# A change to a kernel

A Trainium2 kernel in raw Bass. Each change is traced through the code before it is run; then its result is given, and at the end why.

## The inputs

From the reference program:

~~~python
D_MODEL = 1024
BATCH = 1
SEQ = 1024
DEPTH = 1
GRID_W = 64
CTX_LEN = 256
N_MOD = 6
D_MIX = D_MODEL
D_REC = D_MIX // 2
REC_HEADS = 8
REC_HEAD_DIM = D_REC // REC_HEADS
CONV_W = 4
LRU_C = 8.0
D_POOL = D_MIX // 4
POOL_WINDOWS = (2, 4, 8, 16)
POOL_GROUP = D_POOL // len(POOL_WINDOWS)
D_FOUR = D_MIX - D_REC - D_POOL
FOUR_HEADS = 4
FOUR_HEAD_DIM = D_FOUR // FOUR_HEADS
D_IN = 2 * D_REC + D_POOL + D_FOUR
N_GROUPS = 4
EXPERTS_PER_GROUP = 4
N_EXPERTS = N_GROUPS * EXPERTS_PER_GROUP
TOP_K_EXPERT = 2
D_EXPERT = 512
EPS = 1e-6
kernel_name = 'hybrid_rglru_pool_fourier_hmoe_dit'
~~~

The reference program's inputs, by name, type and shape:

~~~text
x: float32 [1, 1024, 1024]
c: float32 [1, 1024]
ctx: float32 [1, 256, 1024]
c_ctx: float32 [1024]
mod_w: float32 [1, 1024, 6144]
mod_b: float32 [1, 6144]
norm_mix_g: float32 [1, 1024]
norm_ffn_g: float32 [1, 1024]
w_in: float32 [1, 1024, 1536]
conv_w: float32 [1, 4, 512]
conv_b: float32 [1, 512]
rec_gate_a_w: float32 [1, 2, 8, 64, 64]
rec_gate_a_b: float32 [1, 2, 512]
rec_gate_x_w: float32 [1, 2, 8, 64, 64]
rec_gate_x_b: float32 [1, 2, 512]
rec_lambda: float32 [1, 2, 512]
pool_w: float32 [1, 4, 64, 64]
pool_scale: float32 [1, 256]
fourier_w: float32 [1, 4, 64, 64]
w_out: float32 [1, 1024, 1024]
router_group_w: float32 [1, 1024, 4]
router_group_b: float32 [1, 4]
router_expert_w: float32 [1, 1024, 16]
router_expert_b: float32 [1, 16]
expert_w_gate: float32 [1, 16, 1024, 512]
expert_w_up: float32 [1, 16, 1024, 512]
expert_w_down: float32 [1, 16, 512, 1024]
final_norm_g: float32 [1024]
~~~

## The kernel

This version passes the check below. Parts that the changes do not touch are left out, as marked.

~~~python
from contextlib import ExitStack
import numpy as np
import concourse.bass as bass
from concourse import mybir
F32 = mybir.dt.float32
F32R = mybir.dt.float32r
BF16 = mybir.dt.bfloat16
I32 = mybir.dt.int32
ALU = mybir.AluOpType
ACT = mybir.ActivationFunctionType
AX = mybir.AxisListType
P = 128
D = 1024
KD = D // P
SEQ = 1024
NT = SEQ // P
CTX = 256
NC_ = CTX // P
ROWS, COLS = 16, 64
D_REC, D_POOL, D_FOUR = 512, 256, 256
D_IN = 2 * D_REC + D_POOL + D_FOUR
NI = D_REC // P
TOT = CTX + SEQ
HALF = 512
# ... lines 25 to 32 left out
NS = MAXT + 3
CO = {}
# ... lines 35 to 48 left out
def constants():
# ... lines 50 to 79 left out
    q = HALF // 2
    even, odd = np.arange(0, HALF, 2), np.arange(1, HALF, 2)
    dft = np.zeros((HALF + 1, HALF))
    dft[0:q] = np.concatenate([np.cos(turn(even, np.arange(q + 1))), np.sin(turn(even, np.arange(1, q)))], axis=1)
    dft[q:HALF] = np.concatenate([np.cos(turn(odd, np.arange(q))), np.sin(turn(odd, np.arange(1, q + 1)))], axis=1)
    dft[HALF, 0:q + 1] = 1.0 - 2.0 * (np.arange(q + 1) % 2)
    return c, dft.astype(np.float32)
def build(nc, x, c, ctx, c_ctx, mod_w, mod_b, norm_mix_g, norm_ffn_g, w_in, conv_w, conv_b, gate_a_w, gate_a_b,
          gate_x_w, gate_x_b, lam, pool_w, pool_scale, fourier_w, w_out, rg_w, rg_b, re_w, re_b, wg, wu, wd,
          final_g, consts, dft, out):
# ... lines 90 to 93 left out
    with es:
# ... lines 95 to 97 left out
        def at(name, shape, dt, off):
            size = int(np.prod(shape[1:])) * (2 if dt == BF16 else 4)
            assert base + off + size <= end, (name, base + off + size - end)
            free_at[0] = max(free_at[0], off + size)
            return nc.alloc_sbuf_tensor_at(name, list(shape), dt, offset=base + off)
        cursor = [0]
        def keep(name, shape, dt=F32):
            off = cursor[0]
            size = int(np.prod(shape[1:])) * (2 if dt == BF16 else 4)
            cursor[0] += (size + 31) // 32 * 32
            return at(name, shape, dt, off)
        def sem(name):
            return es.enter_context(nc.semaphore(name))
        bank = [es.enter_context(nc.psum_tensor(f"bank{i}", [P, HALF], F32)) for i in range(8)]
# ... lines 112 to 117 stand in the diff
        sh_mix = keep("sh_mix", [P, KD, 2])
        silu_c = keep("silu_c", [P, 2, KD])
        rw = keep("rw", [P, KD, NG + NE])
# ... lines 121 to 127 left out
        PHASE = cursor[0]
        def K(name):
            return cst[:, CO[name][0]:CO[name][1]]
        ident, ones = K("ident"), K("ones")
        def V(name, i=None):
            a, b = PV[name]
            return pv[:, a:b] if i is None else pv[:, a + i:a + i + 1]
# ... lines 135 to 148 stand in the diff
        y_hi = at("y_hi", [P, NT, KD, P], F32R, rec0 + 32768)
        w_lo = at("w_lo", [P, KD, D], F32R, PHASE)
        y_lo = at("y_lo", [P, NT, KD, P], F32R, PHASE + 32768)
# ... lines 152 to 155 left out
        U = [at(f"U{d}", [P, TOT], F32, o + 5120 * d) for d in range(2)]; o += 10240
        ZPL = TOT + 6
        zpad = at("zpad", [P, ZPL], F32, o)
# ... lines 159 to 164 stand in the diff
        C1 = at("C1", [P, ROWS, COLS + 16], F32, o + 8192)
        zfold = [at(f"zfold{m}", [P, 2, 2, 256], F32, o + 2016 + 4096 * m) for m in range(2)]
        Vf = at("Vf", [P, 2, 4, 2, P], F32, o + 2016 + 8192); o += 16384
        ctxt = at("ctxt", [P, NC_, D], F32, rec0 + 35840)
        dtab = at("dtab", [P, 4, HALF], F32, rec0 + 4096)
        mwide = [mring[:, q].rearrange("p k n -> p (k n)").rearrange("p (a n) -> p a n", n=D) for q in range(2)]
        mfirst = mwide + [at(f"mfirst{n}", [P, 2, D], F32, PHASE + 8192 * (n - 2))[:] for n in range(2, 6)] + \
# ... lines 172 to 175 left out
        dalt = at("dalt", [1, HALF], F32, rec0 + 14336)
        bdg = at("bdg", [P, 4, NI, P], F32, o); o += 8192
# ... lines 178 to 180 left out
        wfb = at("wfb", [P, 2, P], F32, o); o += 1024
        csw = [cst[:, CO["cos64"][0]:CO["sin64"][1]], wfb[:].rearrange("p m n -> p (m n)")]
        wpb = at("wpb", [P, 2, P], F32, o)
        vmid = at("vmid", [1, 2, P], F32, o); o += 1024
        lamw = at("lamw", [P, 6, 2 * NI], F32, o); o += 192
        hb_ = at("hb_", [P, 4, NI], F32, o); o += 64
# ... lines 187 to 195 left out
        o = PHASE
        Y0, H0 = PHASE + 32768, rec0 + 32768
        raw_gu = [at(f"raw_gu{j}", [P, 2 * D], F32, (Y0, H0)[j % 2] + 24576 * (j // 2)) for j in range(KE)]
        GU = [(Y0 + 8192, H0 + 8192), (Y0 + 16384, H0 + 16384), (PHASE, PHASE + 8192), (PHASE + 16384, PHASE + 24576)]
        gu = [[at(f"gu{j}_{n}", [P, 2 * D], F32R, GU[j][n]) for n in range(2)] for j in range(KE)]
        dn = [[at(f"dn{j}_{n}", [P, D], F32R, PHASE + 73728 + 8192 * j + 4096 * n) for n in range(2)] for j in range(KE)]
# ... lines 202 to 205 left out
        ysc = at("ysc", [P, 2, D], F32, PHASE + 65536)
        oh = at("oh", [P, 2 * NT, P], BF16, PHASE + 65536)
        oh0 = at("oh0", [P, NT, P], BF16, PHASE + 65536 + 4096)
        o = H0 + 32768 + 8544
        sg = at("sg", [P, HALF], F32, o); o += 2048
# ... lines 211 to 250 left out
        s_prow = sem("constants_and_parameters_in")
        s_x = [sem(f"x_in{n}") for n in range(3)]
# ... lines 253 to 259 left out
        s_mod = [sem(f"modw_in{n}") for n in range(4)]
        s_modu = sem("first_modw_used")
        s_modp = sem("late_modw_used_by_pe")
        s_win = [sem(f"win_in{n}") for n in range(3)]
# ... lines 264 to 270 left out
        s_sph, s_spl, s_scr = sem("split_hi"), sem("split_lo"), sem("ffn_scale_ready")
# ... lines 272 to 281 left out
        s_z = sem("z_ready")
# ... lines 283 to 291 left out
        s_gth = sem("gelu_tanh")
        s_gel = sem("gelu_ready")
        s_pd = sem("pool_diff")
# ... lines 295 to 305 left out
        s_mst = sem("mod_row_stored")
# ... lines 307 to 363 left out
        s_tpv = sem("h_ready_vector")
# ... lines 365 to 370 left out
        s_fm = sem("final_mean")
        s_fr = sem("final_root")
        s_fo = sem("final_row")
# ... lines 374 to 380 stand in the diff
        UNITS = [(ct, part) for part in (0, 1) for ct in COLT[0:2]]
        UNITS += [(ct, part) for ct in COLT[2:] for part in ((("c",) if ct[0] == "x" else ()) + (0, 1))]
        UNIT = {u: n for n, u in enumerate(UNITS)}
        GPARTS = [(CTX, HALF), (CTX + HALF, HALF), (0, CTX)]
        GUNITS = [(i, d, g, q) for i in range(NI) for d in range(2) for g in range(2) for q in range(3)]
        NMC = 6 * D // 256
        MORD = (0, 1, 2, 5, 3, 4)
        mod_fill = lambda n: 2 + (n - 2 * MCH) // 2 + 1
        XPARTS = (range(0, 4), range(4, 8), range(8, 10))
        def turned(n):
            return bank[n if n < KD else 4 + n % 4][:, 0:HALF if n < 2 * KD else CTX]
        MCH = D // 256
# ... lines 393 to 396 left out
        def _(sp):
            xv = x[0].rearrange("(t p) d -> p t d", p=P)
            mv = mod_w[0].rearrange("(k p) n -> p k n", p=P)
            def load_mod(n):
                if n < 2 * MCH + 2:
                    sp.wait_ge(s_modu, 4)
                else:
# ... lines 404 to 420 stand in the diff
            sp.dma_start(ctxt[:], ctx[0].rearrange("(t p) d -> p t d", p=P)).then_inc(s_x[2], 16)
            sp.wait_ge(s_z0, 4)
            for d in range(2):
# ... lines 424 to 427 left out
            for h in range(2):
                sp.dma_start(wfb[64 * h:64 * h + 64, :, 64 * h:64 * h + 64],
# ... lines 430 to 436 left out
            everywhere = lambda a: a.partition_broadcast(P).rearrange("p a n -> p (a n)")
            def store_row(i):
                sp.wait_ge(s_mrow, i + 1)
                sp.dma_start(mod_d[i].rearrange("(c n) -> c n", c=4), mquart[0:P:32, i, :]).then_inc(s_mst, 16)
            def spread_row(i):
# ... lines 442 to 461 stand in the diff
            sp.dma_start(dalt[:], dft[HALF:HALF + 1]).then_inc(s_dalt, 16)
            sp.dma_start(dtab[:], dft[0:HALF].rearrange("(k p) n -> p k n", p=P)).then_inc(s_dft, 16)
            sp.dma_start(xr[0][:], xv[:, 0]).then_inc(s_xr[0], 16)
            for h in range(2):
# ... lines 466 to 471 stand in the diff
            x1v = x1_d[0:SEQ].rearrange("(t p) d -> p t d", p=P)
            xnv = xn_d.rearrange("(t p) d -> p t d", p=P)
            def load_gate_up(e, j):
                for g, w in enumerate((wg, wu)):
                    sp.dma_start(raw_gu[j][:, g * D:(g + 1) * D].rearrange("p (k n) -> p k n", n=HALF),
# ... lines 477 to 480 left out
            for t in range(NT):
# ... lines 482 to 491 left out
                if t + NX < NT:
                    sp.wait_ge(s_x1d[t % NX], 16 * (t // NX + 1))
                    sp.wait_ge(s_t2, 2 * t + 2)
                    sp.dma_start(xr[t % NX][:], xv[:, t + NX]).then_inc(s_xr[t % NX], 16)
# ... lines 496 to 538 left out
        def _(pool):
# ... lines 540 to 542 left out
            pool.memset(wfb[:], 0.0).then_inc(s_z0, 1)
            pool.memset(wpb[:], 0.0).then_inc(s_z0, 1)
            pool.wait_ge(s_prow, 16 * (len(PV) + 1))
            pool.tensor_copy(tri_b[:], K("tri")).then_inc(s_tri, 1)
            pool.tensor_copy(ones_b[:], ones).then_inc(s_tri, 1)
            pool.tensor_copy(tokb[:, 0:2 * NT], K("tok128")).then_inc(s_tri, 1)
            pool.tensor_copy(tokb[:, 2 * NT:], K("tokp")).then_inc(s_tri, 1)
            chain = [0]
            def link(ins):
                chain[0] += 1
                ins.then_inc(s_pc, 1)
# ... lines 554 to 556 left out
            for m in range(2):
                z = yT[:, :, 4 + m, :]
                pool.wait_ge(s_zu, UNIT[(("p", m), 1)] + 1)
                if m == 1:
                    pool.wait_ge(s_pd, 1)
# ... lines 562 to 587 left out
                pool.tensor_tensor(z4, C0[:, :, 0:COLS].rearrange("p (t r) c -> p t r c", r=2), z4,
                                   ALU.subtract).then_inc(s_pd, 1)
# ... lines 590 to 649 left out
        def _(pe):
            pe.wait_ge(s_prow, 16 * (len(PV) + 1))
            pe.transpose(bank[7][:, 0:NPV], prow[0:NPV, :], ident[0:NPV, 0:NPV]).then_inc(s_pvp, 1)
            pe.wait_ge(s_silu, 1)
            def first_mod(n):
                m, q = n // MCH, n % MCH
                pe.wait_ge(s_mod[n // 2], 32)
                for kk in range(2):
                    k = 2 * q + kk
                    for c4 in range(4):
                        mm = pe.matmul(bank[6 + m][32 * c4:32 * c4 + 32, 0:256],
                                       silu_q[:, k].rearrange("p r g -> p (r g)"),
                                       mfirst[n][:, kk, 256 * c4:256 * c4 + 256], start=k == 0, stop=k == KD - 1)
                mm.then_inc(s_modu, 1)
            def turn_in(n):
                if KD - 2 <= n < KD:
                    pe.wait_ge(s_scsh, 1)
                if n >= KD:
                    pe.wait_ge(s_tpa if n % 2 == 0 else s_tpv, (n - 4) // 2 + 1)
                part, k = n // KD, n % KD
                for t in range(4 if part < 2 else NC_):
                    src = xt[:, 4 * part + t] if part < 2 else ctxt[:, t]
                    mm = pe.transpose(turned(n)[:, t * P:(t + 1) * P], src[:, k * P:(k + 1) * P], ident)
                mm.then_inc(s_tpe, 1)
            def mod_columns(m):
                pe.wait_ge(s_mcol, m + 1)
                for j in range(2):
                    mm = pe.matmul(bank[6][:, 256 + 8 * (2 * m + j):256 + 8 * (2 * m + j + 1)],
# ... lines 678 to 689 stand in the diff
            def z_unit(n, part, steps=range(KD)):
                ct = COLT[n]
                u = UNIT[(ct, part)]
                if 0 in steps:
# ... lines 694 to 704 stand in the diff
                    mm.then_inc(s_z, 1)
            def z_tile(n):
                for part in ((("c",) if COLT[n][0] == "x" else ()) + (0, 1)):
                    z_unit(n, part)
            turn_in(KD - 2)
            turn_in(KD - 1)
            z_unit(0, 0)
            z_unit(1, 0, range(0, 4))
# ... lines 713 to 715 left out
            z_unit(1, 0, range(4, KD))
            for n in range(KD + 4, 2 * KD):
                turn_in(n)
            z_unit(0, 1)
# ... lines 720 to 722 left out
            z_unit(1, 1, range(0, 4))
            for n in range(2 * KD + 4, 3 * KD):
                turn_in(n)
            z_unit(1, 1, range(4, KD))
            pe.wait_ge(s_tpa, 3 * KD // 2)
            pe.wait_ge(s_tpv, 3 * KD // 2)
            pe.wait_ge(s_bd, 16 * 12)
# ... lines 730 to 736 stand in the diff
                if d == 0:
                    pe.wait_ge(s_conv, i + 1)
                for g in range(2):
                    for q, (a, w) in enumerate(GPARTS):
                        n = GUNITS.index((i, d, g, q))
                        if n >= 3:
# ... lines 743 to 761 stand in the diff
                            mm = pe.matmul(bank[7][32 * c4:32 * c4 + 1, h * P:(h + 1) * P], ident[0:NPV, r:r + 1],
                                           prow[0:NPV, :], start=False, stop=h == 1)
                    mm.then_inc(s_mprod, 1)
            def pool_products():
                pe.wait_ge(s_pd, 2)
# ... lines 767 to 777 left out
            def middle_row(m):
                pe.wait_ge(s_zu, UNIT[(("f", m), 1)] + 1)
                pe.matmul(bank[5][0:1, m * P:(m + 1) * P], (zf0, zf1)[m][:, HALF:HALF + 1], csw[m][:, 0:P], start=True,
                          stop=True).then_inc(s_vm, 1)
            def feature_product(m):
                pe.wait_ge(s_fold, m + 1)
                for j in range(2):
                    u = NU + 2 * m + j
                    pe.wait_ge(s_zu, u - 3)
                    for i in range(2):
                        for g in range(2):
                            a = (2 * i + g) * P
                            mm = pe.matmul(bank[u % 4][:, a:a + P], zfold[m][:, g, j, i * P:(i + 1) * P],
                                           csw[m][:, g * P:(g + 1) * P], start=True, stop=True)
                    mm.then_inc(s_z, 1)
            def token_transform(m):
# ... lines 794 to 798 left out
                    b, w = FB[m][i // 2], 257 - i // 2
                    pe.matmul(b[:, 0:w], Vf[:, m, i, 0], dtab[:, i, 0:w], start=i % 2 == 0, stop=False)
                    pe.matmul(b[:, w:], Vf[:, m, i, 1], dtab[:, i, w:], start=False, stop=i == 3)
# ... lines 802 to 817 stand in the diff
                else:
                    z_unit(10, 0, range(0, 4))
                gates(i, 1)
            z_unit(10, 0, range(4, KD))
            z_unit(10, 1)
            pool_products()
            middle_row(0)
            z_tile(11)
            feature_product(0)
            pe.wait_ge(s_scr, 1)
# ... lines 828 to 840 left out
            def out_half(t, h, steps=range(KD)):
# ... lines 842 to 846 left out
                for k in steps:
                    if u == 0:
                        pe.wait_ge(s_spl, 1 + max(SPLIT.index(("w", k)), SPLIT.index(("y", k))))
                    cols, b = slice(h * HALF, (h + 1) * HALF), bank[(u + 2) % 4]
# ... lines 851 to 863 left out
            def logits(t, h):
# ... lines 865 to 867 left out
                for c4 in range(4):
                    mm = pe.matmul(bank[6][32 * c4:32 * c4 + 32, 0:P], rw2[:, 4 * h + c4, :], h2[:, 4 * h + c4, :],
# ... lines 870 to 872 left out
            def logit_sum(t):
# ... lines 874 to 876 left out
                pe.matmul(bank[7][:, 0:NG + NE], lgq[:], K("four"), start=True, stop=True).then_inc(s_lgp, 1)
# ... lines 878 to 938 left out
            def gate_up(E, par, j):
# ... lines 940 to 942 left out
                for g, kk in order:
                    k, a = 2 * j + kk, g * D + kk * HALF
                    w_hi, w_lo = gu[j][0][:, a:a + HALF], gu[j][1][:, a:a + HALF]
# ... lines 946 to 957 left out
            def down(s, E, j):
# ... lines 959 to 962 left out
                for h in range(2):
                    w_hi = dn[j][0][:, h * HALF:(h + 1) * HALF]
                    w_lo = dn[j][1][:, h * HALF:(h + 1) * HALF]
# ... lines 966 to 997 left out
            for j in range(KE):
                down(W - 1, NE - 1, j)
# ... lines 1000 to 1006 stand in the diff
                     ("convw", conv_w[0].rearrange("k (i q) -> (k i) q", q=P)), ("convb", rows(conv_b[0])),
# ... lines 1008 to 1017 stand in the diff
            A_(lamw[:, 1], lamw[:, 0], ACT.Exp, scale=-1.0).then_inc(s_lame, 1)
            def squares(b):
                act.wait_ge(s_x[b], 16)
                for t in XPARTS[b]:
                    src = xt[:, t] if t < NT else ctxt[:, t - NT]
                    if t >= 2:
                        act.wait_ge(s_ss, t - 1)
                    A_(AA[t % 2][:, 0:D], src, ACT.Square, accum_out=stat[:, t:t + 1]).then_inc(s_ss, 1)
                act.wait_ge(s_ms, b + 1)
                cols = stat[:, XPARTS[b][0]:XPARTS[b][-1] + 1]
                A_(cols, cols, ACT.Sqrt).then_inc(s_sq, 1)
            def h_units(part):
                for n in range(part * KD, (part + 1) * KD, 2):
                    k, g = n % KD, part // 2
                    dst = hTc[:, k, :] if part == 2 else hT[:, part, k, :]
                    act.wait_ge(s_tpe, n + 1)
                    A_(dst, turned(n), ACT.Identity, scale=sc_mix[:, k, g:g + 1],
                       bias=sh_mix[:, k, g:g + 1]).then_inc(s_tpa, 1)
            squares(0)
            act.wait_ge(s_modu, MCH)
            A_(mquart[:, 0], bank[6][:, 0:256], ACT.Copy).then_inc(s_mcol, 1)
# ... lines 1039 to 1044 left out
            def take_p(m, part):
                u = UNIT[(("p", m), part)]
                act.wait_ge(s_z, u + 1)
                A_(yT[:, 4 * part:4 * part + 4, 4 + m, :], bank[u % 4][:].rearrange("p (t n) -> p t n", n=P),
                   ACT.Copy).then_inc(s_zu, 1)
            for part in (0, 1):
                take_p(0, part)
# ... lines 1052 to 1058 stand in the diff
                    act.wait_ge(s_z0, 4)
                else:
                    act.wait_ge(s_conv, i)
                if i >= 2:
                    act.wait_ge(s_y, i - 1)
                for part in parts:
                    u = UNIT[(("x", i), part)]
                    act.wait_ge(s_z, u + 1)
                    w = CTX if part == "c" else HALF
                    zo = 2 if part == "c" else CTX + 5 + part * HALF
                    uo = 0 if part == "c" else CTX + part * HALF
# ... lines 1070 to 1081 stand in the diff
                    A_(gt[:, part * HALF:(part + 1) * HALF], bank[u % 4][:], ACT.Square).then_inc(s_zu, 1)
            def gelu_tanh(i):
                act.wait_ge(s_gp, i + 1)
                A_(gt[:], gt[:], ACT.Tanh, scale=GELU_C).then_inc(s_gth, 1)
            def take_f(m, part):
                u = UNIT[(("f", m), part)]
                act.wait_ge(s_z, u + 1)
                A_((zf0, zf1)[m][:, part * HALF:(part + 1) * HALF], bank[u % 4][:], ACT.Copy).then_inc(s_zu, 1)
            def rec_gates(i):
                if i >= 1:
                    act.wait_ge(s_y, i)
                else:
                    act.wait_ge(s_lamc, 1)
                for d in range(2):
                    for g in range(2):
                        for q, (a, w) in enumerate(GPARTS):
                            n = GUNITS.index((i, d, g, q))
                            act.wait_ge(s_g, n + 1)
                            A_((RH, IH)[g][d][:, a:a + w], bank[4 + n % 3][:, 0:w], ACT.Tanh, scale=0.5,
                               bias=hb_[:, 2 * d + g, i:i + 1]).then_inc(s_gu, 1)
                    act.wait_ge(s_gu, GUNITS.index((i, d, 1, 2)) + 1)
                    A_(AA[d][:], RH[d][:], ACT.Exp, scale=lamw[:, 5, d * NI + i:d * NI + i + 1],
                       bias=lamw[:, 5, d * NI + i:d * NI + i + 1])
                    A_(RH[d][:], RH[d][:], ACT.Tanh, scale=lamw[:, 4, d * NI + i:d * NI + i + 1],
                       bias=lamw[:, 4, d * NI + i:d * NI + i + 1]).then_inc(s_ra, 1)
            def rec_root(i):
                for d in range(2):
                    act.wait_ge(s_rm, 2 * i + d + 1)
                    A_(RH[d][:], RH[d][:], ACT.Sqrt, scale=0.25).then_inc(s_rr, 1)
# ... lines 1111 to 1129 stand in the diff
                act.wait_ge(s_vm, m + 1)
                A_(vmid[:, m], bank[5][0:1, m * P:(m + 1) * P], ACT.Copy).then_inc(s_vmc, 1)
            def take_even(m):
# ... lines 1133 to 1143 stand in the diff
                else:
                    if 4 <= k < 6:
                        act.wait_ge(s_py, 2 * (k - 4) + 2)
                    if k >= 6:
                        act.wait_ge(s_fy, k - 5)
                    A_(y_hi[:, :, k, :], yT[:, :, k, :], ACT.Copy).then_inc(s_sph, 1)
            act.wait_ge(s_mst, 64)
            take_f(0, 0)
            take_f(0, 1)
            for q in range(4):
                m, h = q // 2, q % 2
                act.wait_ge(s_pm, q + 1)
                A_(yT[:, 4 * h:4 * h + 4, 4 + m, :], bank[6 + q % 2][:].rearrange("p (t n) -> p t n", n=P), ACT.Copy,
                   scale=V("psc", m)).then_inc(s_py, 1)
            take_middle(0)
            act.wait_ge(s_y, NI)
# ... lines 1160 to 1180 left out
            def square_half(t, h):
                hs = slice(h * HALF, (h + 1) * HALF)
                act.wait_ge(s_x1, 2 * t + h + 1)
                A_(xm[t % 2][:, hs], xr[t % NX][:, hs], ACT.Square,
                   accum_out=stat[:, 10 + 2 * t + h:11 + 2 * t + h]).then_inc(s_ss2, 1)
            def root(t):
                act.wait_ge(s_ms2, t + 1)
                A_(stat[:, 44 + t:45 + t], stat[:, 44 + t:45 + t], ACT.Sqrt, bias=stat[:, 60:61]).then_inc(s_rt2, 1)
            def take_turned(t, h):
# ... lines 1190 to 1192 left out
                A_(h2[:, 4 * h:4 * h + 4, :], bank[4 + h][:].rearrange("p (k n) -> p k n", n=P),
                   ACT.Copy).then_inc(s_h2, 1)
            def hi_gate_up(e1, j):
                act.wait_ge(s_rgu[j], 32 * e1 + 32)
                A_(gu[j][0][:], raw_gu[j][:], ACT.Copy).then_inc(s_hgu, 1)
            def quarters(t):
# ... lines 1199 to 1201 left out
                A_(lgq[:], bank[6][:, 0:P], ACT.Copy).then_inc(s_lgc, 1)
# ... lines 1203 to 1220 left out
            A_(R_["d"], R_["d"], ACT.Exp).then_inc(s_e2, 1)
            act.wait_ge(s_e1, 2)
            A_(R_["ex"], R_["ex"], ACT.Exp).then_inc(s_e2, 1)
            for j in range(2, KE):
                hi_gate_up(0, j)
            def hi_down(e1, j):
                act.wait_ge(s_rdn[j], 16 * e1 + 16)
                A_(dn[j][0][:], raw_dn[j][:], ACT.Copy).then_inc(s_hdn, 1)
            def hi_rows(q, p2, r):
                act.wait_ge(s_xgt, 2 * q + r + 1)
                A_(xp[:, p2, 0, 4 * r:4 * r + 4, :], bank[(3, 6)[r]][:].rearrange("p (k n) -> p k n", n=P),
                   ACT.Copy).then_inc(s_xgh, 1)
# ... lines 1233 to 1245 left out
            def tanh_and_rows(s, nxt):
                act.wait_ge(s_gate, s + 1)
                A_(sg[:], bank[0][:], ACT.Tanh, scale=0.5).then_inc(s_sg, 1)
                for r in range(2):
                    hi_rows(s + 1, nxt, r)
            def hidden_hi(s):
                act.wait_ge(s_hT, s + 1)
                A_(hp[:, 0], bank[7][:].rearrange("p (k n) -> p k n", n=P), ACT.Copy).then_inc(s_hfr, 1)
# ... lines 1254 to 1259 left out
            A_(sg[:], bank[0][:], ACT.Tanh, scale=0.5).then_inc(s_sg, 1)
# ... lines 1261 to 1288 left out
            def final_square(n, src):
                if n >= 2:
                    act.wait_ge(s_fs, n - 1)
                A_(fj[n % 2][:], src, ACT.Square, accum_out=stat[:, 28 + n:29 + n]).then_inc(s_fs, 1)
            def final_root(b):
                act.wait_ge(s_fm, b + 1)
                cols = stat[:, FCOLS[b][0]:FCOLS[b][-1] + 1]
                A_(cols, cols, ACT.Sqrt).then_inc(s_fr, 1)
# ... lines 1297 to 1307 left out
        def _(dve):
            chain = [0]
            def link(ins):
                chain[0] += 1
                ins.then_inc(s_dv, 1)
# ... lines 1313 to 1356 left out
            def h_units(part):
                for n in range(part * KD + 1, (part + 1) * KD, 2):
# ... lines 1359 to 1361 left out
                    ts(dst, turned(n), sc_mix[:, k, g:g + 1],
                       sh_mix[:, k, g:g + 1], ALU.mult, ALU.add).then_inc(s_tpv, 1)
            scale_rows(0)
            mb_ = V("modb").unsqueeze(2)
            for m, to in ((0, sh_mix), (1, sc_mix)):
                if m == 1:
                    dve.wait_ge(s_modu, 2 * MCH)
# ... lines 1369 to 1382 left out
            def conv(i):
                dve.wait_ge(s_zu, UNIT[(("x", i), 1)] + 1)
                for a, b, w in ((0, 0, CTX), (CTX, CTX + 3, SEQ)):
                    u = U[i % 2][:, a:a + w]
                    for tap in (0, 1, 3):
                        ins = stt(out=u, in0=zpad[:, b + tap:b + tap + w], scalar=V("convw", tap * NI + i), in1=u,
                                  op0=ALU.mult, op1=ALU.add)
                        if tap != 3:
                            link(ins)
                ins.then_inc(s_conv, 1)
            def gelu_poly(i):
                dve.wait_ge(s_zu, UNIT[(("g", i), 1)] + 1)
# ... lines 1395 to 1408 left out
            def rec_scan(i):
                for d in range(2):
# ... lines 1411 to 1414 left out
                    else:
                        r = lambda b_, lo, hi: b_[:, lo:hi][:, ::-1]
                        link(dve.tensor_tensor_scan(r(RH[1], 0, CTX), r(AA[1], 0, CTX), r(IH[1], 0, CTX), 0.0,
                                                    ALU.mult, ALU.add))
                        link(dve.tensor_tensor_scan(r(RH[1], CTX, TOT), r(AA[1], CTX, TOT), r(IH[1], CTX, TOT),
                                                    RH[1][:, 0:1], ALU.mult, ALU.add))
                link(tt(RH[0][:, CTX:], RH[0][:, CTX:], RH[1][:, CTX:], ALU.add))
# ... lines 1422 to 1436 stand in the diff
                    tt(y_lo[:, :, k, :], yT[:, :, k, :], y_hi[:, :, k, :].bitcast(F32), ALU.subtract).then_inc(s_spl, 1)
            def fold(m):
                zf = (zf0, zf1)[m]
                dve.wait_ge(s_zu, UNIT[(("f", m), 1)] + 1)
                for g, op in enumerate((ALU.add, ALU.subtract)):
                    tt(zfold[m][:, g, 0, 1:256], zf[:, 2:HALF:2], zf[:, HALF + 2::2][:, ::-1], op)
                    tt(zfold[m][:, g, 1, :], zf[:, 1:HALF:2], zf[:, HALF + 1::2][:, ::-1], op)
                dve.memset(zfold[m][:, 1, 0, 0:1], 0.0)
                dve.tensor_copy(zfold[m][:, 0, 0, 0:1], zf[:, 0:1]).then_inc(s_fold, 1)
            def four_sums(m):
# ... lines 1447 to 1449 left out
                tt(cp[:, 1, 0:256], ev[:, 0:256], od[:, 0:256], ALU.subtract)
                tt(sp2[:, 0, 1:256], od[:, 256:511], ev[:, 257:HALF], ALU.add)
                tt(sp2[:, 1, 1:256], od[:, 256:511], ev[:, 257:HALF], ALU.subtract)
                dve.memset(sp2[:, :, 0:1], 0.0)
                dve.tensor_copy(cp[:, :, 256:257], ev[:, 256:257].unsqueeze(1).to_broadcast([P, 2, 1]))
                link(dve.tensor_copy(sp2[:, :, 256:257], od[:, 511:HALF].unsqueeze(1).to_broadcast([P, 2, 1])))
                two = lambda a: a.rearrange("p (t n) -> p t n", n=P)
                y = lambda t: yT[:, t:t + 2, 6 + m, :]
                tt(y(0), two(cp[:, 0, 0:256]), two(sp2[:, 0, 0:256]), ALU.add)
                tt(y(6)[:, ::-1, ::-1], two(cp[:, 0, 1:257]), two(sp2[:, 0, 1:257]), ALU.subtract)
                tt(y(2)[:, ::-1, ::-1], two(cp[:, 1, 1:257]), two(sp2[:, 1, 1:257]), ALU.add)
                tt(y(4), two(cp[:, 1, 0:256]), two(sp2[:, 1, 0:256]), ALU.subtract).then_inc(s_fy, 1)
            dve.wait_ge(s_pd, 2)
# ... lines 1463 to 1466 left out
            stt(out=scr[:], in0=scr[:], scalar=1.0, in1=gff[:], op0=ALU.add, op1=ALU.mult).then_inc(s_scr, 1)
# ... lines 1468 to 1486 left out
            def lo_gate_up(e1, j):
                dve.wait_ge(s_hgu, 4 * e1 + j + 1)
                tt(gu[j][1][:], raw_gu[j][:], gu[j][0][:].bitcast(F32), ALU.subtract).then_inc(s_logu[j], 1)
# ... lines 1490 to 1542 left out
            tt(R_["d"], lg, b4(R_["m"]), ALU.subtract).then_inc(s_e1, 1)
# ... lines 1544 to 1548 left out
            tt(R_["ex"], R_["m2"], R_["m1"], ALU.subtract).then_inc(s_e1, 1)
# ... lines 1550 to 1568 left out
            def lo_rows(q, p2, r):
                dve.wait_ge(s_xgh, 2 * q + r + 1)
                tt(xp[:, p2, 1, 4 * r:4 * r + 4, :], bank[(3, 6)[r]][:].rearrange("p (k n) -> p k n", n=P),
                   xp[:, p2, 0, 4 * r:4 * r + 4, :].bitcast(F32), ALU.subtract).then_inc(s_xgr, 1)
# ... lines 1573 to 1607 left out
            ts(rv[:, 1], so[:], K("tokp"), None, ALU.mult).then_inc(s_oh, 1)
# ... lines 1609 to 1626 left out
            for c3 in range(3):
                ins = tt(rg[:, c3], so[:], w3[:, c3].unsqueeze(2).to_broadcast([P, 2 * NT, NS]), ALU.mult)
            ins.then_inc(s_rg, 1)
            def lo_down(e1, j):
                dve.wait_ge(s_hdn, 4 * e1 + j + 1)
                tt(dn[j][1][:], raw_dn[j][:], dn[j][0][:].bitcast(F32), ALU.subtract).then_inc(s_lod[j], 1)
# ... lines 1633 to 1648 left out
            def hidden_lo(s):
                dve.wait_ge(s_hfr, s + 1)
                tt(hp[:, 1], bank[7][:].rearrange("p (k n) -> p k n", n=P), hp[:, 0].bitcast(F32),
                   ALU.subtract).then_inc(s_hps, 1)
# ... lines 1653 to 1743 left out
~~~

## The check

Each version is built for the chip and then run in the instruction-level simulator with its race detector on. The run must end, and the outputs must be finite and agree with the reference within bounds. A version can fail by a data race, a semaphore race, a deadlock, NaN or inf, wrong values, a read of memory that it has not written, or a refusal by the build. The simulator fills memory that was never written with NaN and refuses most reads of bytes that still belong to an earlier tile.

## Change 1, to the kernel above

~~~diff
--- before.py
+++ after.py
@@ -112,6 +112,7 @@
         FB = [(bank[6], bank[7]), (bank[0], bank[1])]
         cst = keep("cst", [P, NCONST])
         pv = keep("pv", [P, NPV])
+        hh_g = at("hh_g", [P, 4, HALF], F32R, cursor[0])
         g2 = keep("g2", [P, D])
         g5 = keep("g5", [P, D])
         sc_mix = keep("sc_mix", [P, KD, 2])
@@ -135,14 +136,18 @@
         o = PHASE
         hT = at("hT", [P, 2, KD, HALF], F32, o)
         wout_sb = at("wout_sb", [P, KD, D], F32, o); o += 32768
+        h_lo = at("h_lo", [P, 2, KD, HALF], F32R, PHASE)
+        hh_y = at("hh_y", [P, NT, KD, P], F32R, o)
+        hc_lo = at("hc_lo", [P, KD, CTX], F32R, o + 32768)
         yT = at("yT", [P, NT, KD, P], F32, o)
         xt = at("xt", [P, NT, D], F32, o); o += 32768
         hTc = at("hTc", [P, KD, CTX], F32, o)
         scr = at("scr", [P, D], F32, o)
         shr = at("shr", [P, D], F32, o + 4096); o += 8192
+        wlo = at("wlo", [P, 3, KD, P], F32R, o)
         wring = at("wring", [P, 3, KD, P], F32, o); o += 12288
-        mring = at("mring", [P, 2, KD, 256], F32, o)
-        gff = at("gff", [P, D], F32, o); o += 16384
+        hh_m = at("hh_m", [P, KD, HALF], F32R, o)
+        mring = at("mring", [P, 2, KD, 256], F32, o); o += 16384
         mquart = at("mquart", [P, 4, 256], F32, o); o += 4096
         rec0 = o
         w_hi = at("w_hi", [P, KD, D], F32R, PHASE + 73728)
@@ -159,6 +164,8 @@
         o += 5152
         gz = [at(f"gz{d}", [P, SEQ], F32, o + 4096 * d) for d in range(2)]
         gt = at("gt", [P, SEQ], F32, o + 8192); o += 12288
+        whi = at("whi", [P, 3, KD, P], F32R, o)
+        gff = at("gff", [P, D], F32, o + 12288)
         P0 = at("P0", [P, 2 * ROWS, COLS], F32, o)
         P1 = at("P1", [P, 2 * ROWS, COLS], F32, o + 8192)
         C0 = at("C0", [P, ROWS, COLS + 16], F32, o)
@@ -374,7 +381,25 @@
         s_out = sem("out_stored")
         s_xl = sem("last_rows_moved")
         s_xla = sem("last_rows_summed")
-        SPLIT = [("y", k) for k in range(6)] + [("w", k) for k in range(KD)] + [("y", 6), ("y", 7)]
+        R0 = 6
+        SPLIT = [("h", a) for a in range(4)] + [("c", a) for a in range(2)] + [("z", R0)]
+        SPLIT += [("h", a) for a in range(4, 8)] + [("z", n) for n in range(R0 + 1, 12)]
+        S0 = len(SPLIT)
+        SPLIT += [("y", k) for k in range(6)] + [("w", k) for k in range(KD)] + [("y", 6), ("y", 7)]
+        def hi_home(n, a):
+            if n == "c":
+                return hh_y[:, :, 2 + a, :]
+            if a >= 4:
+                return hh_m[:, 2 * a - 8:2 * a - 6, :].rearrange("p k (t n) -> p (k t) n", n=P)
+            if a >= 2:
+                return hh_g[:, 2 * a - 4:2 * a - 2, :].rearrange("p k (t n) -> p (k t) n", n=P)
+            return hh_y[:, :, 6 + a, :]
+        def hi_block(part, k):
+            if part == "c":
+                return hi_home("c", k // 4)[:, 2 * (k % 4):2 * (k % 4) + 2]
+            return hi_home("h", (KD * part + k) // 2)[:, 4 * (k % 2):4 * (k % 2) + 4]
+        def lo_block(part, k):
+            return (hc_lo[:, k, :] if part == "c" else h_lo[:, part, k, :]).rearrange("p (t n) -> p t n", n=P)
         COLT = [("p", 0), ("p", 1), ("x", 0), ("g", 0), ("x", 1), ("g", 1), ("x", 2), ("g", 2), ("x", 3), ("g", 3),
                 ("f", 0), ("f", 1)]
         OFF = {"x": 0, "g": D_REC, "p": 2 * D_REC, "f": 2 * D_REC + D_POOL}
@@ -404,17 +429,24 @@
                     sp.wait_ge(s_modp, n - 1 - 2 * MCH)
                 m, c4 = MORD[n // MCH], n % MCH
                 sp.dma_start(mwide[n % 2], mv[:, 2 * c4:2 * c4 + 2, m * D:(m + 1) * D]).then_inc(s_mod[n % 2], 16)
-            for n in range(2 * MCH):
+            def load_first(n):
                 m, c4 = n // MCH, n % MCH
                 sp.dma_start(mfirst[n], mv[:, 2 * c4:2 * c4 + 2, m * D:(m + 1) * D])\
                     .then_inc(s_mod[n // 2], 16)
+            for n in range(2):
+                load_first(n)
+            sp.dma_start(xt[:, 0:4], xv[:, 0:4]).then_inc(s_x[0], 16)
+            for n in range(2, 2 * MCH):
+                load_first(n)
             wv = w_in[0].rearrange("(k p) n -> p k n", p=P)
             def load_win(n):
                 if n >= 3:
                     sp.wait_ge(s_z, UNIT[(COLT[n - 3], 1)] + 1)
                 a = OFF[COLT[n][0]] + COLT[n][1] * P
                 sp.dma_start(wring[:, n % 3], wv[:, :, a:a + P]).then_inc(s_win[n % 3], 16)
+            sp.wait_ge(s_modu, MCH)
             load_win(0)
+            sp.wait_ge(s_modu, MCH + 2)
             load_win(1)
             sp.dma_start(xt[:, 4:8], xv[:, 4:8]).then_inc(s_x[1], 16)
             load_win(2)
@@ -442,20 +474,28 @@
                 sp.wait_ge(s_mst, 16 * i + 16)
                 sp.dma_start((g2, g5, shr, scr)[i][:], everywhere(mod_d[i:i + 1]))\
                     .then_inc((s_g2, s_g2, s_shin, s_scin)[i], 16)
-            for n in range(2):
-                load_mod(2 * MCH + n)
-            for n in range(3, len(COLT)):
+            def load_late(a, b):
+                for n in range(a, b):
+                    load_mod(2 * MCH + n)
+            load_late(0, 2)
+            load_win(3)
+            load_win(4)
+            load_late(2, 7)
+            load_win(5)
+            load_late(7, 11)
+            store_row(0)
+            load_win(6)
+            load_late(11, 15)
+            store_row(1)
+            load_win(7)
+            load_late(15, 16)
+            store_row(2)
+            load_win(8)
+            store_row(3)
+            for n in range(9, len(COLT)):
                 load_win(n)
-                if n >= 5:
-                    load_mod(2 * MCH + 2 * (n - 4))
-                    load_mod(2 * MCH + 2 * (n - 4) + 1)
-                if n in (7, 9, 11):
-                    store_row((n - 7) // 2)
-                if n in (8, 10):
-                    spread_row((n - 8) // 2)
             spread_row(2)
-            store_row(3)
-            sp.wait_ge(s_modp, 4 * MCH)
+            sp.wait_ge(s_pd, 2)
             sp.dma_start(gff[:], everywhere(norm_ffn_g[0:1])).then_inc(s_scin, 16)
             spread_row(3)
             sp.wait_ge(s_y, NI)
@@ -466,6 +506,8 @@
                 sp.wait_ge(s_z, UNIT[(COLT[-1], h)] + 1)
                 sp.dma_start(wout_sb[:, 4 * h:4 * h + 4],
                              w_out[0].rearrange("(k p) n -> p k n", p=P)[:, 4 * h:4 * h + 4]).then_inc(s_wout[h], 16)
+            for i in range(2):
+                spread_row(i)
             sp.wait_ge(s_dftu, 2)
             for t in range(1, NX):
                 sp.dma_start(xr[t][:], xv[:, t]).then_inc(s_xr[t], 16)
@@ -678,12 +720,14 @@
                                    mquart[:, m, j * P:(j + 1) * P],
                                    ident.rearrange("p (c r) -> p c r", c=4)[:, :, 0:2], start=True, stop=True)
                 mm.then_inc(s_mtr, 1)
-            for n in range(6):
+            for n in range(MCH):
                 first_mod(n)
             mod_columns(0)
             pe.wait_ge(s_xs, 4)
             for n in range(KD - 2):
                 turn_in(n)
+            for n in range(MCH, 2 * MCH - 2):
+                first_mod(n)
             first_mod(6)
             first_mod(7)
             mod_columns(1)
@@ -694,11 +738,22 @@
                     pe.wait_ge(s_win[n % 3], 16 * (n // 3 + 1))
                     if u >= 4:
                         pe.wait_ge(s_zu, u - 3)
+                    if n >= R0:
+                        pe.wait_ge(s_spl, SPLIT.index(("z", n)) + 1)
                 o_ = bank[u % 4][:, 0:CTX] if part == "c" else bank[u % 4][:]
                 for k in steps:
                     if (ct, part) in ((("p", 0), 0), (("p", 0), 1), (("x", 0), "c")):
                         c_ = KD * (2 if part == "c" else part) + k
                         pe.wait_ge(s_tpa if k % 2 == 0 else s_tpv, c_ // 2 + 1)
+                    if n >= R0:
+                        if n == R0 and k % 2 == 0:
+                            pe.wait_ge(s_spl, SPLIT.index(("c", k // 4) if part == "c" else ("h", 4 * part + k // 2)) + 1)
+                        w_h, w_l = whi[:, n % 3, k, :], wlo[:, n % 3, k, :]
+                        x_h, x_l, oz = hi_block(part, k), lo_block(part, k), o_.rearrange("p (t n) -> p t n", n=P)
+                        pe.matmul(oz, w_h, x_h, start=k == 0, stop=False)
+                        pe.matmul(oz, w_h, x_l, start=False, stop=False)
+                        mm = pe.matmul(oz, w_l, x_h, start=False, stop=k == KD - 1)
+                        continue
                     src = hTc[:, k, :] if part == "c" else hT[:, part, k, :]
                     mm = pe.matmul(o_, wring[:, n % 3, k, :], src, start=k == 0, stop=k == KD - 1)
                 if KD - 1 in steps:
@@ -730,7 +785,7 @@
             pe.wait_ge(s_pv, 1)
             for m in range(2):
                 for q, name in enumerate(("cos64", "sin64")):
-                    mm = pe.matmul(bank[7][:, (2 * m + q) * P:(2 * m + q + 1) * P], K(name), wfb[:, m, :],
+                    mm = pe.matmul(bank[5][:, (2 * m + q) * P:(2 * m + q + 1) * P], K(name), wfb[:, m, :],
                                    start=True, stop=True)
             mm.then_inc(s_csw, 1)
             def gates(i, d):
@@ -743,19 +798,18 @@
                             pe.wait_ge(s_gu, n - 2)
                         pe.matmul(bank[4 + n % 3][:, 0:w], bdg[:, 2 * d + g, i, :], U[i % 2][:, a:a + w],
                                   start=True, stop=True).then_inc(s_g, 1)
-            def mod_pair(j):
-                i = j // 2
-                if j % 2 == 0 and i:
+            def late_mod(s):
+                i, n = s // MCH, 2 * MCH + s
+                if s % MCH == 0 and i:
                     pe.wait_ge(s_mrow, i)
-                for n in (2 * MCH + 2 * j, 2 * MCH + 2 * j + 1):
-                    pe.wait_ge(s_mod[n % 2], 16 * mod_fill(n))
-                    for h in range(2):
-                        k = 2 * (n % MCH) + h
-                        for c4 in range(4):
-                            mm = pe.matmul(bank[7][32 * c4:32 * c4 + 1, 0:256], silu_c[:, 0, k:k + 1],
-                                           mwide[n % 2][:, h, 256 * c4:256 * c4 + 256], start=k == 0, stop=False)
-                    mm.then_inc(s_modp, 1)
-                if j % 2:
+                pe.wait_ge(s_mod[n % 2], 16 * mod_fill(n))
+                for h in range(2):
+                    k = 2 * (n % MCH) + h
+                    for c4 in range(4):
+                        mm = pe.matmul(bank[7][32 * c4:32 * c4 + 1, 0:256], silu_c[:, 0, k:k + 1],
+                                       mwide[n % 2][:, h, 256 * c4:256 * c4 + 256], start=k == 0, stop=False)
+                mm.then_inc(s_modp, 1)
+                if s % MCH == MCH - 1:
                     for c4 in range(4):
                         for h in range(2):
                             r = PV["modb"][0] + KD * MORD[i + 2] + 2 * c4 + h
@@ -802,16 +856,32 @@
                 pe.wait_ge(s_vmc, m + 1)
                 pe.wait_ge(s_dalt, 16)
                 pe.matmul(FB[m][0][:, 0:257], vmid[:, m], dalt[:, 0:257], start=False, stop=True).then_inc(s_dftu, 1)
-            z_tile(2)
+            def unit_and_mods(n, part, s):
+                z_unit(n, part, range(0, 4))
+                late_mod(s)
+                z_unit(n, part, range(4, KD))
+                late_mod(s + 1)
+            late_mod(0)
+            late_mod(1)
+            z_unit(2, "c")
+            unit_and_mods(2, 0, 2)
+            unit_and_mods(2, 1, 4)
             pe.wait_ge(s_cswc, 1)
-            mod_pair(0)
             for i in range(NI):
-                if i:
+                if i == 1:
+                    unit_and_mods(4, 0, 10)
+                    unit_and_mods(4, 1, 12)
+                elif i:
                     z_unit(2 * i + 2, 0)
                     z_unit(2 * i + 2, 1)
-                    mod_pair(2 * i)
-                z_tile(2 * i + 3)
-                mod_pair(2 * i + 1)
+                if i == 0:
+                    unit_and_mods(3, 0, 6)
+                    unit_and_mods(3, 1, 8)
+                elif i == 1:
+                    unit_and_mods(5, 0, 14)
+                    z_unit(5, 1)
+                else:
+                    z_tile(2 * i + 3)
                 gates(i, 0)
                 if i < NI - 1:
                     z_unit(2 * i + 4, "c")
@@ -1000,7 +1070,6 @@
         @block.scalar
         def _(act):
             A_ = act.activation
-            xv = x[0].rearrange("(t p) d -> p t d", p=P)
             rows = lambda a: a.rearrange("(r q) -> r q", q=P)
             prows = [("c", rows(c[0])), ("cc", rows(c_ctx)), ("gmix", rows(norm_mix_g[0])),
                      ("gffn", rows(norm_ffn_g[0])), ("modb", rows(mod_b[0])),
@@ -1008,10 +1077,9 @@
                      ("ba", gate_a_b[0].rearrange("d (i q) -> (d i) q", q=P)),
                      ("bx", gate_x_b[0].rearrange("d (i q) -> (d i) q", q=P)),
                      ("lam", lam[0].rearrange("d (i q) -> (d i) q", q=P)), ("psc", rows(pool_scale[0]))]
+            act.dma_start(cst[:], consts).then_inc(s_prow, 16)
             for name, src in prows:
                 act.dma_start(prow[PV[name][0]:PV[name][1], :], src).then_inc(s_prow, 16)
-            act.dma_start(cst[:], consts).then_inc(s_prow, 16)
-            act.dma_start(xt[:, 0:4], xv[:, 0:4]).then_inc(s_x[0], 16)
             act.wait_ge(s_pv, 1)
             A_(silu_c[:].rearrange("p a k -> p (a k)"), pv[:, 0:2 * KD], ACT.Tanh, scale=0.5).then_inc(s_sil, 1)
             act.wait_ge(s_lam, 1)
@@ -1052,7 +1120,7 @@
                 take_p(1, part)
             act.wait_ge(s_csw, 1)
             for m in range(2):
-                ins = A_(csw[m], bank[7][:, 256 * m:256 * m + 256], ACT.Copy)
+                ins = A_(csw[m], bank[5][:, 256 * m:256 * m + 256], ACT.Copy)
             ins.then_inc(s_cswc, 1)
             def take_x(i, parts):
                 if i == 0:
@@ -1070,12 +1138,12 @@
                     A_(zpad[:, zo:zo + w], bank[u % 4][:, 0:w], ACT.Copy)
                     A_(U[i % 2][:, uo:uo + w], bank[u % 4][:, 0:w], ACT.Identity, scale=V("convw", 2 * NI + i),
                        bias=V("convb", i)).then_inc(s_zu, 1)
-            def take_g(i):
+            def take_g(i, parts):
                 if i >= 2:
                     act.wait_ge(s_y, i - 1)
                 if i >= 1:
                     act.wait_ge(s_gel, i)
-                for part in (0, 1):
+                for part in parts:
                     u = UNIT[(("g", i), part)]
                     act.wait_ge(s_z, u + 1)
                     A_(gz[i % 2][:, part * HALF:(part + 1) * HALF], bank[u % 4][:], ACT.Copy)
@@ -1111,19 +1179,60 @@
             def mod_row(i):
                 act.wait_ge(s_mprod, i + 1)
                 A_(mquart[:, i], bank[7][:, 0:256], ACT.Copy).then_inc(s_mrow, 1)
-            for i in range(NI):
+            flat = lambda a: a.rearrange("p k (t n) -> p (k t) n", n=P)
+            def early_hi_part(what, a):
+                if what == "z":
+                    act.wait_ge(s_win[a % 3], 16 * (a // 3 + 1))
+                    if a == R0:
+                        act.wait_ge(s_pd, 2)
+                    A_(whi[:, a % 3], wring[:, a % 3], ACT.Copy).then_inc(s_sph, 1)
+                elif what == "c":
+                    act.wait_ge(s_tpv, 3 * KD // 2)
+                    A_(hi_home("c", a), flat(hTc[:, 4 * a:4 * a + 4]), ACT.Copy).then_inc(s_sph, 1)
+                else:
+                    act.wait_ge(s_tpv, KD)
+                    if a == 4:
+                        act.wait_ge(s_modp, 4 * MCH)
+                    A_(hi_home("h", a), flat(hT[:, a // 4, 2 * (a % 4):2 * (a % 4) + 2]), ACT.Copy).then_inc(s_sph, 1)
+            take_x(0, ("c", 0))
+            mod_row(0)
+            take_x(0, (1,))
+            take_g(0, (0,))
+            mod_row(1)
+            take_g(0, (1,))
+            rec_gates(0)
+            gelu_tanh(0)
+            for what, a in SPLIT[0:7]:
+                early_hi_part(what, a)
+            take_x(1, ("c",))
+            rec_root(0)
+            take_x(1, (0,))
+            mod_row(2)
+            take_x(1, (1,))
+            take_g(1, (0,))
+            mod_row(3)
+            for what, a in SPLIT[7:11]:
+                early_hi_part(what, a)
+            take_g(1, (1,))
+            rec_gates(1)
+            gelu_tanh(1)
+            early_hi_part("z", 7)
+            for i in range(2, NI):
                 take_x(i, ("c",))
-                if i:
-                    rec_root(i - 1)
+                rec_root(i - 1)
                 take_x(i, (0, 1))
-                take_g(i)
-                mod_row(i)
+                early_hi_part("z", 2 * i + 4)
+                take_g(i, (0,))
+                early_hi_part("z", 2 * i + 5)
+                take_g(i, (1,))
                 rec_gates(i)
                 gelu_tanh(i)
             rec_root(3)
             NU = len(UNITS)
             def take_v(j):
                 act.wait_ge(s_z, NU + j + 1)
+                if j == 0:
+                    act.wait_ge(s_scr, 1)
                 A_(Vf[:, j // 2, 2 * (j % 2):2 * (j % 2) + 2].rearrange("p i g n -> p (i g n)"), bank[(NU + j) % 4][:],
                    ACT.Copy).then_inc(s_zu, 1)
             def take_middle(m):
@@ -1133,11 +1242,9 @@
                 act.wait_ge(s_dftu, m + 1)
                 A_(xm[m][:, 0:HALF], FB[m][0][:], ACT.Copy).then_inc(s_fc, 1)
             def split_hi(i):
-                what, k = SPLIT[i]
+                what, k = SPLIT[S0 + i]
                 if what == "w":
                     act.wait_ge(s_wout[k // 4], 16)
-                    if k == 3:
-                        act.wait_ge(s_scr, 1)
                     if k == 7:
                         act.wait_ge(s_fold, 1)
                     A_(w_hi[:, k, :], wout_sb[:, k, :], ACT.Copy).then_inc(s_sph, 1)
@@ -1422,15 +1529,41 @@
                 tiles = lambda a: a.rearrange("p (t n) -> p t n", n=P)
                 stt(out=yT[:, :, i, :], in0=tiles(gz[i % 2][:]), scalar=0.5, in1=tiles(RH[0][:, CTX:]), op0=ALU.mult,
                     op1=ALU.mult).then_inc(s_y, 1)
+            def early_lo_part(what, a):
+                dve.wait_ge(s_sph, SPLIT.index((what, a)) + 1)
+                if what == "z":
+                    ins = tt(wlo[:, a % 3], wring[:, a % 3], whi[:, a % 3].bitcast(F32), ALU.subtract)
+                elif what == "c":
+                    dve.wait_ge(s_z, UNIT[(COLT[R0 - 2], "c")] + 1)
+                    ins = tt(flat(hc_lo[:, 4 * a:4 * a + 4]), flat(hTc[:, 4 * a:4 * a + 4]),
+                             hi_home("c", a).bitcast(F32), ALU.subtract)
+                else:
+                    dve.wait_ge(s_z, UNIT[(COLT[R0 - 1], a // 4)] + 1)
+                    two = lambda h: flat(h[:, a // 4, 2 * (a % 4):2 * (a % 4) + 2])
+                    ins = tt(two(h_lo), two(hT), hi_home("h", a).bitcast(F32), ALU.subtract)
+                ins.then_inc(s_spl, 1)
+            flat = lambda a: a.rearrange("p k (t n) -> p (k t) n", n=P)
             for i in range(NI):
                 conv(i)
+                if i == 1:
+                    for what, a in SPLIT[0:7]:
+                        early_lo_part(what, a)
+                elif i > 1:
+                    early_lo_part("z", 2 * i + 4)
                 gelu_poly(i)
+                if i == 1:
+                    for what, a in SPLIT[7:11]:
+                        early_lo_part(what, a)
+                elif i > 1:
+                    early_lo_part("z", 2 * i + 5)
                 rec_input(i)
                 gelu_end(i)
+                if i == 1:
+                    early_lo_part("z", 7)
                 rec_scan(i)
             def split_lo(i):
-                what, k = SPLIT[i]
-                dve.wait_ge(s_sph, i + 1)
+                what, k = SPLIT[S0 + i]
+                dve.wait_ge(s_sph, S0 + i + 1)
                 if what == "w":
                     tt(w_lo[:, k, :], wout_sb[:, k, :], w_hi[:, k, :].bitcast(F32), ALU.subtract).then_inc(s_spl, 1)
                 else:
~~~

### Trace

1. The diff, in order.
 - Layout: `hh_g` (8192 B) over `g2`/`g5`; `h_lo` over `hT`; `hh_y` over `yT`; `hc_lo` over `hTc`; `wlo` over `wring`; `hh_m` over `mring`; `whi` over `P0`/`P1`; `gff` moved to `whi`+12288.
 - `SPLIT` gets 16 early entries (`S0`=16), with `hi_block`/`lo_block`.
 - SP: `xt[:,0:4]` comes from SP after two `load_first`; `load_win(0)` and `(1)` wait on `s_modu`; late loads, `store_row` and `spread_row` are reordered; the `gff` load waits `s_pd` 2; `spread_row(0)`, `(1)` move after the `wout_sb` loads.
 - PE: first mods split around `turn_in`; `z_unit` uses three F32R products from n=6; csw goes to bank 5; `mod_pair` becomes `late_mod`, two per unit.
 - ACT: constants first, the loop unrolled with `early_hi_part`, `take_v(0)` waits `s_scr`, that wait leaves `split_hi`.
 - DVE: `early_lo_part`, indices shifted by `S0`.

2. Start-up. Does `load_win(1)` deadlock on `s_modu` 6? PE runs mods 0–3, `mod_columns(0)`, then `s_xs` 4, `turn_in` 0–5, mods 4 and 5. `xt[:,0:4]` and all eight `load_first` are issued before either wait, and of SP's loads `squares(0)` needs only the one on `s_x[0]`. The transposes use banks 0–5 and the mods banks 6 and 7. Both waits can be met.

3. Late mods against SP. s=2 needs `s_modp` 1 and s=6 needs 5. `late_mod(4)` waits `s_mrow` 1; ACT runs `mod_row(0)` right after `take_x(0, ("c", 0))`, and `s_mprod` 1 follows `late_mod(3)` in unit (2,0). `load_win(5)` waits z(2,1), which sits between `late_mod(4)` and `(5)`, both already loaded. s=8 waits mrow 2 (after `take_g(0,(0,))`, z(3,0)); s=12 waits mrow 3 (after x1 part 0, z(4,0)); s=15 loads at modp 14, which is `late_mod(13)`. No cycle.

4. Bank 5 for csw. Transposes n≥8 use banks 4–7, and PE waits `s_tpa` and `s_tpv` at 12 before csw. Gates use banks 4, 5, 6 and begin after `pe.wait_ge(s_cswc, 1)`. Bank 7 is left to `late_mod`. No collision there.

5. Early splits, first trip. ACT reaches `SPLIT[0:7]` after `gelu_tanh(0)`. ("z",6) waits `s_win[0]` 48 (`load_win(6)`, after z(3,1)) and `s_pd` 2, which frees `P0`/`P1`. DVE's ("h",0) waits z(5,0) and ("c",0) waits z(4,"c"), the last F32 readers of `hT` part 0 and `hTc`. PE's z(6,"c") waits `s_spl` 7, which DVE reaches after `conv(1)`; z(5,0) precedes it in PE order. ("h",4..7) waits `s_modp` 16 before touching `mring`. These edges meet.

6. Middle and last trips. ("z",9) refills `whi` slot 0 after `s_win[0]` 64; SP had waited z(6,1), so slot 0 has no reader. ("z",10) follows z(7,1), ("z",11) follows z(8,1). SPLIT numbers for z 7–11 are 11–15, issued in that order by ACT and DVE.

7. Shapes. `flat(hTc[:, 4a:4a+4])` gives 4×2 rows of 128, and `hi_block("c",k)` takes rows 2(k%4). For `h`, 2×4 rows, starting at 4(k%2). `oz` is [P,2 or 4,128] to match. The high parts are written as F32R by ACT and the low parts by DVE from F32 views; PSUM stays F32. Operands are legal.

8. Homes of the high parts. `yT` columns 2 and 3 hold c until z(8,"c"). `rec_scan(2)` writes column 2, but needs gates (2,1), which PE issues after z(8,"c"), and matmuls finish in program order. Columns 6 and 7 are rewritten by `four_sums`, after z_tile(11). `g2`/`g5` arrive after `s_z` of (11,1). `shr` and `scr` arrive after `load_win(11)` waited z(8,1), so `hc_lo` is finished.

9. `whi` against `zfold` and `Vf`. zfold[0] covers 2016–6112 (slots 0 and 1), written once f0 is taken, hence after n=10. zfold[1] reaches 10208 (slot 2), after f1. `Vf` starts at 10208, over slot 2 and `gff`; `take_v(0)` waits `s_z` past n=11 and now `s_scr`. That replaces the `k == 3` wait. `w_hi` k=3 now lies on `hh_m` part 1; the lines placing `split_hi` are left out, but k=2 already needed n=11 finished (slot 2 of `wring`) and precedes it on ACT.

10. `s_mst`. `store_row(i)` waits `s_mrow` i+1, then increments `s_mst` by 16; it does not wait for earlier stores. `spread_row(i)` waits `s_mst, 16 * i + 16`. Old order: store 0, spread 0 (16), store 1, spread 1 (32), store 2, spread 2 (48), store 3, spread 3 (64): no later store was ever issued when a wait ran, so each threshold was the total of all increments issued.
 New order: stores 0, 1, 2, 3 are all issued, then `load_win(9..11)`, then `spread_row(2)` waiting 48 of a possible 64. Stores 0, 1 and 3 also add up to 48.

11. Does anything order store 2 before that wait, or store 3 after it? SP's waits between them are `s_z` of units of n=6, 7, 8. PE's work there depends on ACT and DVE, neither of which waits on `s_mst` in that span. ACT's `act.wait_ge(s_mst, 64)` comes after its whole loop, before `take_f(0,0)`, and z(8,1) does not need it. Being on one SP queue does not order the stores' completion increments: the Trainium skill's DMA page says completion is not FIFO per issuing engine, and that two DMAs in flight on one semaphore can satisfy a wait meant for the first. The passing code respects this elsewhere: `first_mod` waits 32 for both loads of one `s_mod`. `spread_row(3)` waits the full 64, and `spread_row(0)`, `(1)` come after it, so only the 48 is ambiguous.

12. Other shared DMA semaphores. `s_x[0]` still gets one increment; `s_prow` is waited at its total; `s_win[n%3]` refills follow a consumed fill; `s_mod` late refills follow `s_modu` 4 or `s_modp`. `s_g2` and `s_scin` each gather two loads, with the consumers' lines left out.

13. Weighing. The splits, banks and dependency order close; the riskiest of those, `w_hi` over `hh_m`, rests on an order already needed. The one open place is the 48 wait with store 3's increment unordered against it, independent of data. In time the stores probably finish long before, so values would likely be right; a detector that judges by ordering should report a semaphore race. The remaining doubt is whether it counts same-queue DMAs as ordered.

Verdict before the run: it fails with a semaphore race (chance of passing: 30 in 100).

### Result

The version failed with a semaphore race.

~~~text
SemaphoreRace: SP (I-295) waits for semaphore $165 mod_row_stored >= 48, which can be met by SP (I-265) (incremented it to 16), SP (I-277) (incremented it to 32), SP (I-283) (incremented it to 48) and also by SP (I-277) (incremented it to 32), SP (I-283) (incremented it to 48), SP (I-287) (incremented it to 64): on hardware the wait may pass after either.
~~~

## Trying a fix

Step 10 found it: in the message `SP (I-295)` is the wait of `spread_row(2)` for 48 on `mod_row_stored`, and `I-265`, `I-277`, `I-283`, `I-287` are stores 0 to 3, any three of which reach 48. All four stores now precede every spread, so the shared wait needs their total, 64.

~~~diff
--- before.py
+++ after.py
@@ -472,5 +472,5 @@
                 sp.dma_start(mod_d[i].rearrange("(c n) -> c n", c=4), mquart[0:P:32, i, :]).then_inc(s_mst, 16)
             def spread_row(i):
-                sp.wait_ge(s_mst, 16 * i + 16)
+                sp.wait_ge(s_mst, 64)
                 sp.dma_start((g2, g5, shr, scr)[i][:], everywhere(mod_d[i:i + 1]))\
                     .then_inc((s_g2, s_g2, s_shin, s_scin)[i], 16)
~~~

Only four stores increment `s_mst`, so 64 has one meaning and proves every row of `mod_d` written. All four are issued before `spread_row(2)`, and `store_row(3)` has already met its `s_mrow` wait, so no new cycle arises. No space or count changes. The remaining risk is a fault hidden behind the first stop, such as the moved `gff` or the left-out consumers of `s_g2` and `s_scin`; the printed order of these looks sound. Chance of passing: 84 in 100.

The patched version passed the check.

The run confirms that a threshold of 64 clears the race and exposes no second fault in the simulator; the patched version was not run on a chip. The patch cures the fault. It gives up letting `spread_row(2)` start while store 3 is in flight, which a semaphore per row would keep. The forecast's "the printed order of these looks sound" is a guess for the consumers of `s_g2` and `s_scin`, whose lines are left out.

## Why change 1 failed

The deciding rule is the check's: a wait must not be reachable by different sets of increments that nothing orders. The Trainium skill's DMA page agrees, since two DMAs in flight on one semaphore can pass a wait early. Before the change each spread was issued before the next store, which protected every threshold. The second set in the message, stores 1 to 3, leaves out store 0, whose row `spread_row(2)` does not read.

The trace in hindsight. The forecast was right. Step 10 decided it with the count, and step 11 closed the escape by finding no wait that orders the stores. The result settles step 13's doubt: sharing a queue does not order the completion increments of these stores. Steps 10 and 11 hold for the increments. Step 9 rested partly on left-out lines placing `split_hi`, and step 12 left the consumers of `s_g2` and `s_scin` open; the pass of the patched version supports both in the simulator only.

To carry over. When DMA stores that share one semaphore are issued ahead of the waits, recheck each threshold: a wait below the total issued by then can be met by the wrong subset, unless the increments it leaves out are ordered after the ones it counts, or the waiting engine has already waited for the full total. Where neither holds, ask for the full total, use separate semaphores, or issue the later stores after the wait.
